# A change to a kernel

A Trainium2 kernel in raw Bass. Each change is traced through the code before it is run; then its result is given, and at the end why.

## The inputs

From the reference program:

~~~python
D_MODEL = 1024
BATCH = 1
SEQ = 128
DEPTH = 1
DEC_BATCH = 1
DEC_SEQ = 512
PAST_LEN = 128
GRID_W = 64
RMS_EPS = 1e-6
S5_WIDTH = D_MODEL // 2
S5_GROUP = 16
S5_GROUPS = S5_WIDTH // S5_GROUP
S5_STATE = 64
HG_HEADS = 4
HG_DK = 128
HG_DV = (D_MODEL // 2) // HG_HEADS
HG_WIDTH = HG_HEADS * HG_DV
HG_KW = HG_HEADS * HG_DK
HG_CHUNK = 64
N_EXPERTS = 16
N_GROUPS = 4
EXPERTS_PER_GROUP = N_EXPERTS // N_GROUPS
TOP_K = 2
D_FF = D_MODEL
MOE_BLOCK = 128
IN_COLS = S5_WIDTH + 3 * HG_KW + 2 * HG_WIDTH + 2 * D_MODEL
IN_SPLITS = (S5_WIDTH, S5_WIDTH + HG_KW, S5_WIDTH + 2 * HG_KW, S5_WIDTH + 3 * HG_KW,
             S5_WIDTH + 3 * HG_KW + HG_WIDTH, S5_WIDTH + 3 * HG_KW + 2 * HG_WIDTH,
             S5_WIDTH + 3 * HG_KW + 2 * HG_WIDTH + D_MODEL)
kernel_name = 'hybrid_s5_hgrn2_moe_diffusion_step'
~~~

The reference program's inputs, by name, type and shape:

~~~text
x_prompt: float32 [1, 128, 1024]
x_sample: float32 [1, 512, 1024]
state_s5_re: float32 [1, 1, 2, 32, 64]
state_s5_im: float32 [1, 1, 2, 32, 64]
state_hg: float32 [1, 1, 2, 4, 128, 128]
c: float32 [1, 1024]
c_ctx: float32 [1024]
w_ada: float32 [1, 1024, 6144]
b_ada: float32 [1, 6144]
norm1_w: float32 [1, 1024]
norm2_w: float32 [1, 1024]
w_in: float32 [1, 1024, 5120]
s5_lam_re: float32 [1, 2, 32, 64]
s5_lam_im: float32 [1, 2, 32, 64]
s5_log_step: float32 [1, 2, 32]
s5_b_re: float32 [1, 32, 64, 16]
s5_b_im: float32 [1, 32, 64, 16]
s5_c_re: float32 [1, 32, 16, 64]
s5_c_im: float32 [1, 32, 16, 64]
s5_d: float32 [1, 32, 16]
s5_w_glu: float32 [1, 512, 512]
s5_b_glu: float32 [1, 512]
hg_lb_logits: float32 [1, 2, 512]
hg_norm_w: float32 [1, 512]
w_br_s5: float32 [1, 512, 1024]
w_br_hg: float32 [1, 512, 1024]
w_out: float32 [1, 1024, 1024]
router_w: float32 [1024, 16]
router_b: float32 [16]
moe_w_gate: float32 [1, 16, 1024, 1024]
moe_w_up: float32 [1, 16, 1024, 1024]
moe_w_down: float32 [1, 16, 1024, 1024]
norm_f_w: float32 [1024]
~~~

## The kernel

This version passes the check below. Parts that the changes do not touch are left out, as marked.

~~~python
import itertools
import numpy as np
import concourse.bass as bass
from concourse import mybir
from contextlib import ExitStack
F32 = mybir.dt.float32
I32 = mybir.dt.int32
U8 = mybir.dt.uint8
ALU = mybir.AluOpType
ACT = mybir.ActivationFunctionType
AX = mybir.AxisListType
P = 128
D = 1024
KD = D // P
SAMPLE = 512
PROMPT = 128
TOK = SAMPLE + PROMPT
HALF = TOK // 2
CH = TOK // P
# ... lines 20 to 25 left out
GROUPS, STATE, GC = 32, 64, 16
# ... lines 27 to 32 left out
LEVELS = 7
SMALL_LEVELS = 5
# ... lines 35 to 40 stand in the diff
Y_ROWS = NBLK * MB
DFF = 1024
KF = DFF // P
STAGED = 10
# ... lines 45 to 61 left out
SMALL_COLS = _at
# ... lines 63 to 65 left out
def hybrid_step(nc, x_t, x_rows, pos_rows, small, const, masks, stream, w_out, norm_f, hg_state, router_w,
                w_gate, w_up, w_down, y_rows, s5_new, hg_new):
    ctx = ExitStack()
    with ctx:
        def sem(name):
            return ctx.enter_context(nc.semaphore(name))
        base = nc.sbuf_base
        base = (base + 63) // 64 * 64
        def at(name, offset, shape, dt=F32):
            return nc.alloc_sbuf_tensor_at(name, shape, dt, offset=base + offset)
        top = [0]
# ... lines 77 to 83 left out
        sm = put("small_params", [P, SMALL_COLS])
# ... lines 85 to 105 left out
        ring0 = top[0]
        ring = put("weight_ring", [P, RING, KD, P])
        qs0 = top[0]
# ... lines 109 to 123 left out
        end = top[0]
        top[0] = end + 2048
# ... lines 126 to 157 left out
        gates = at("gates", qs0 + 20480, [P, 2, 2, 2, HALF])
        mtmp = at("merge_tmp", qs0 + 30720, [P, 2, HALF])
        row_src = at("row_source", qs0 + 33280, [P, 64])
        row_out = at("row_out", qs0 + 33536, [64, P])
        a2_row = at("scale2_row", pool0, [P, 2, D])
        b2_row = at("shift2_row", pool0 + 8192, [P, 2, D])
        wo = at("w_out_sb", pool0 + 30720, [P, KD, D])
        xp = at("x_and_pos", pool0 + 63488, [P, 2, 2, D])
        x2 = at("x2", small_end, [P, CH, D])
        g2_row = at("gate2_row", ring0, [P, 2, D])
        nf_row = at("norm_f_row", ring0 + 8192, [P, D])
        g1_row = at("gate1_row", gone, [P, 2, D])
        h2 = at("h2", qs0 + 20480, [P, CH, D])
        h2_t = [at(f"h2_t{c}", ring0 + 12288 + 4096 * (c % 3), [P, KD, P]) for c in range(CH)]
# ... lines 172 to 178 stand in the diff
        ada_rows2 = [ada_rows, ada_rows_b]
        rt = at("router_tiles", gone, [P, 24, CH * EXPERTS])
        rcmp = at("router_compare", gone + 24 * 320, [P, 2, CH * EXPERTS * EPG])
        rint = at("router_ints", gone + 24 * 320 + 2560, [P, 80], I32)
        rw_scaled = at("router_w_scaled", end + 4096, [P, 2, KD, 32])
        rw_shift = at("router_w_shift", end + 6144, [P, KD, 2, EXPERTS])
        rbias = at("router_bias", end + 7168, [P, 2, EXPERTS])
        raw = at("router_raw", end + 7296, [P, CH, EXPERTS])
        part = at("router_parts", end + 7616, [P, 2, P])
        assert end + 7616 + 1024 <= top[0]
# ... lines 189 to 208 stand in the diff
        def pair(job):
            n = job % 3
            return ps[:, 2 * n:2 * n + 2, 0:HALF]
        def pair_flat(job):
            n = job % 3
            return ps[:, 2 * n:2 * n + 2, :]
        def bank(job):
            return ps[:, 6 + job % 2, :]
        u_dram = nc.dram_tensor("u_scratch", [4, P, BLK, NB], F32, kind="Internal").ap()
        g_dram = nc.dram_tensor("g_scratch", [GROUPS, GC, BLK, NB], F32, kind="Internal").ap()
        x_sorted = nc.dram_tensor("x_sorted", [X_ROWS, D], F32, kind="Internal").ap()
        rows_dram = nc.dram_tensor("rows_dram", [64, P], F32, kind="Internal").ap()
        y_sorted = nc.dram_tensor("y_sorted", [Y_ROWS, D], F32, kind="Internal").ap()
# ... lines 222 to 235 left out
        gu_in = [sem(f"gu_in{s}") for s in range(KF)]
        dn_in = [sem(f"dn_in{s}") for s in range(KF)]
        stage_in = [sem(f"stage_in{s}") for s in range(STAGED)]
        stage_full = sem("stage_full")
        slot_free = sem("slot_free")
        slot_filled = sem("slot_filled")
        gate_free = sem("gate_free")
        route_ready = sem("route_ready")
        gu_done = sem("gu_done")
        down_done = sem("down_done")
# ... lines 246 to 264 left out
        rw_in = sem("rw_in")
        rw_ready = sem("rw_ready")
# ... lines 267 to 273 stand in the diff
        got_in = [sem(f"got_in{s}") for s in range(CH)]
# ... lines 275 to 281 stand in the diff
        y_last_ready = sem("y_last_ready")
        summed = sem("summed")
# ... lines 284 to 303 left out
        xt_copied = sem("xt_copied")
        silu_ready = sem("silu_ready")
# ... lines 306 to 322 left out
        logit_in = sem("logit_in")
        sel_ready = sem("sel_ready")
# ... lines 325 to 331 stand in the diff
        for name, count in (("ada1a", 2), ("ss1", 1), ("ada1b", 2), ("u", 4), ("v", 5), ("gt", 8), ("x", 8), ("ff", 4), ("fb_a", 2),
                            ("mid", 34), ("head", 9), ("gate", 12), ("h2t", 10)):
# ... lines 334 to 337 left out
        for name, count in (("ada1", 1), ("k", 4), ("att", 33), ("o", 5),
                            ("rows", 1), ("br", 32), ("wo", 16), ("prefix", 1)):
            V[name] = n
            n += count
        def par(name):
            a, m = SMALL[name]
            return sm[:, a:a + m]
        def con(name):
            a, m = CONST[name]
            return cst[:, a:a + m]
        def bc(ap, axis, m):
# ... lines 349 to 355 stand in the diff
        Y_ZERO = (EXPERTS - 2) * MB
        ZEROED = 16 * ((X_ROWS + P - 1) // P + (Y_ROWS - Y_ZERO + P - 1) // P - 2)
        H2_JOBS = "T0 L0 T1 L1 T2 L2 T3 L3 T4 L4".split()
        def h2_job(kind, c):
            return A["h2t"] + H2_JOBS.index(kind + str(c))
        MID_JOBS = ("Y0 B2 Y1 B3 Y2 Q0 Y3 Q1 Q2 Q3 E0 G0 G1 E1 G2 G3 E2 E3 O0 E4 O1 E5 O2 E6 "
                    "F0 F1 F2 F3 O3 R0 R1 R2 R3 E7").split()
        def mid_job(kind, n):
            return A["mid"] + MID_JOBS.index(f"{kind}{n}")
# ... lines 365 to 388 left out
        def _(sp):
            sp.dma_start(sm[:, :], small).then_inc(small_in, 16)
# ... lines 391 to 410 left out
            sp.dma_start(nf_row[:, :], norm_f[0:1, :].partition_broadcast(P)).then_inc(norm_f_in, 16)
# ... lines 412 to 418 stand in the diff
            first_expert(range(0, 4))
# ... lines 420 to 431 left out
            def next_expert(n, staged):
                b = sp.value_load(rint[0:1, bass.ds(n + START, 1)], min_val=0, max_val=NBLK)
                e = sp.value_load(rint[0:1, bass.ds(n + EXPERT, 1)], min_val=0, max_val=EXPERTS - 1)
                for s in range(staged):
                    sp.wait_ge(slot_filled, n * STAGED + (s + 1 - STAGED))
# ... lines 437 to 462 stand in the diff
            second = sp.value_load(rint[0:1, EXPERT + 1:EXPERT + 2], min_val=0, max_val=EXPERTS - 1)
# ... lines 464 to 472 stand in the diff
            with sp.Fori(2, EXPERTS - 1) as n:
                next_expert(n, STAGED)
# ... lines 475 to 481 left out
        def dest(c, j):
            return rint[:, DEST + CH * j + c:DEST + 1 + CH * j + c]
# ... lines 484 to 490 left out
        def _(pool):
# ... lines 492 to 554 left out
            for c in range(CH):
                for j in range(2):
                    pool.indirect_dma_start(out=x_sorted, out_offset=bass.IndirectOffsetOnAxis(ap=dest(c, j), axis=0),
                                            in_=h2[:, c, :], in_offset=None).then_inc(x_scattered, 16)
            pool.sem_inc(y_copied, 1)
            pool.sem_inc(slot_filled, STAGED)
            pool.wait_ge(route_ready, 1)
            with pool.Fori(1, EXPERTS - 1) as n:
                b = pool.value_load(rint[0:1, bass.ds(n + START, 1)], min_val=0, max_val=NBLK)
                for s in range(STAGED):
                    f = s // 2
                    pool.wait_ge(stage_in[s], n * 16)
                    pool.sem_inc(stage_full, 1)
# ... lines 568 to 574 stand in the diff
            pool.sem_inc(blocks_done, 1)
            pool.wait_ge(blocks_done, 1)
            pool.wait_ge(slot_filled, (EXPERTS - 1) * STAGED)
            for c in range(CH):
                if c >= 2:
                    pool.wait_ge(got_used, c - 1)
                for j in range(2):
                    pool.indirect_dma_start(out=got[2 * (c % 2) + j], out_offset=None, in_=y_sorted,
                                            in_offset=bass.IndirectOffsetOnAxis(ap=dest(c, j), axis=0))\
                        .then_inc(got_in[c], 16)
        @block.scalar
        def _(act):
# ... lines 587 to 609 left out
            nc.scalar.activation(rms[:, :, :], pair(A["ss1"]), ACT.Ln, scale=1.0 / D, bias=eps).then_inc(rms_log, 1)
# ... lines 611 to 623 left out
            def halves(ap):
# ... lines 625 to 639 left out
            for n in range(8):
# ... lines 641 to 648 left out
                nc.scalar.activation(xh[:, SB + 1:NB + 1, c0:c0 + 8].rearrange("p s (a i) -> p a i s", a=2), two,
                                     ACT.Copy).then_inc(act_took, 1)
# ... lines 651 to 792 left out
            take_logit(4)
# ... lines 794 to 850 stand in the diff
                nc.scalar.activation(fsq[:, :], fin[c][:, :], ACT.Square, accum_out=rms2[:, 16 + c:17 + c])\
                    .then_inc(fss_sum, 1)
                act.wait_ge(fss_sum, c + 1)
                nc.scalar.activation(rms2[:, 24 + c:25 + c], rms2[:, 16 + c:17 + c], ACT.Sqrt, scale=1.0 / D, bias=eps)\
                    .then_inc(fss_ready, 1)
        @block.vector
        def _(dve):
            steps = [0]
            vec = nc.vector
            def note(ins):
                steps[0] += 1
                ins.then_inc(dve_step, 1)
# ... lines 863 to 870 left out
            def pos_add():
                xs = x_tt[:, :, 0:SAMPLE].rearrange("p k (r c) -> p k r c", c=64)
                row = bc(par("pos_row").rearrange("p (k r) -> p k r", r=8), 3, 64)
# ... lines 874 to 878 left out
            def norm2(c):
# ... lines 880 to 887 left out
                vec.tensor_tensor(h2[:, c, :], h2[:, c, :], b2_row[:, cv, :], ALU.add).then_inc(h2_ready, 1)
# ... lines 889 to 1052 left out
            vec.nop().then_inc(scan_done, 1)
# ... lines 1054 to 1115 left out
            def take_tiles():
                for a, (c0, c1) in enumerate(TILE_CHUNKS):
# ... lines 1118 to 1120 left out
                    for j in range(4):
                        rows, to = slice(TILE * j, TILE * j + TILE), TILE * (j ^ 1)
# ... lines 1123 to 1125 left out
            def take_halves():
                for a, (c0, c1) in enumerate(HALF_CHUNKS):
# ... lines 1128 to 1130 left out
                    for j in range(2):
                        rows, to = slice(64 * j, 64 * j + 64), 64 * (1 - j)
# ... lines 1133 to 1187 left out
            vec.nop().then_inc(y_s5_ready, 1)
# ... lines 1189 to 1203 left out
            vec.nop().then_inc(dec_ready, 1)
            for j in range(4):
                rows = slice(TILE * j, TILE * j + TILE)
# ... lines 1207 to 1209 left out
            vec.nop().then_inc(att_ready, 1)
# ... lines 1211 to 1217 left out
            vec.nop().then_inc(states_ready, 1)
# ... lines 1219 to 1245 left out
            vec.nop().then_inc(row_out_ready, 1)
# ... lines 1247 to 1285 left out
            vec.nop().then_inc(raw_logit, 1)
# ... lines 1287 to 1339 left out
            cnt, ov, inc, ob, start, after = (rt[:, n, 0:16] for n in (N_CNT, N_OV, N_INC, N_OB, N_START, N_AFTER))
# ... lines 1341 to 1358 left out
            done(vec.tensor_tensor(start, ob, place, ALU.add))
            note(vec.scalar_tensor_tensor(after, start, 1.0, ov, ALU.add, ALU.add))
            done(vec.scalar_tensor_tensor(tile3(N_ROW), bc(start, 1, CH), float(MB), tile3(N_POS), ALU.mult, ALU.add))
# ... lines 1362 to 1367 left out
            for j, n in enumerate((N_A, N_B)):
                done(vec.tensor_tensor(tile3(n), tile3(n), bc(rt[:, N_D5, 5 * j:5 * j + 5], 2, EXPERTS), ALU.is_equal))
# ... lines 1370 to 1375 stand in the diff
            done(vec.tensor_reduce(rt[:, N_T1, 0:NBLK], r1, AX.X, ALU.add))
            note(vec.tensor_copy(rint[:, 0:NBLK], rt[:, N_T1, 0:NBLK]))
            done(vec.tensor_tensor(sq2, bc(ids, 2, EXPERTS), bc(place, 1, EXPERTS), ALU.is_equal))
            done(vec.tensor_tensor(sq1, sq2, bc(start, 1, EXPERTS), ALU.mult))
            note(vec.tensor_reduce(turn, sq1, AX.X, ALU.add))
# ... lines 1381 to 1387 stand in the diff
            done(vec.tensor_scalar(rt[:, N_D5, 10:11], ob[:, 0:1], float(-MB), float(2 * MB), ALU.mult, ALU.add))
            vec.nop().then_inc(route_ready, 1)
            slots = bc(par("count")[:, 0:MB], 1, CH)
            hit1, hit2 = (rcmp[:, j, :].rearrange("p (c t) -> p c t", c=CH) for j in range(2))
            def last_places():
                done(vec.tensor_tensor(rt[:, N_A, 0:10], rt[:, N_D5, 0:10],
                                       rt[:, N_D5, 10:11].broadcast_to((P, 10)), ALU.add))
                note(vec.tensor_scalar(rt[:, N_A, 10:20], rt[:, N_A, 0:10], float(-MB), None, ALU.add))
            def last_hits(u):
                settle()
                note(vec.tensor_tensor(hit1, slots, bc(rt[:, N_A, 10 * u:10 * u + 5], 2, MB), ALU.is_equal))
                done(vec.tensor_tensor(hit2, slots, bc(rt[:, N_A, 10 * u + 5:10 * u + 10], 2, MB), ALU.is_equal))
                note(vec.tensor_tensor(hit1, hit1, bc(rt[:, N_GS, 20:25], 2, MB), ALU.mult))
                note(vec.tensor_tensor(hit2, hit2, bc(rt[:, N_GS, 25:30], 2, MB), ALU.mult))
            def last_pick(u):
                settle()
                note(vec.tensor_tensor(pick[:, u, :, 0, :], hit1, hit2, ALU.add))
                note(vec.tensor_tensor(pick[:, u, :, 1, :], hit1, hit2, ALU.add))
            last2 = dve.value_load(rint[0:1, LAST2:LAST2 + 1], min_val=EXPERTS - 2, max_val=NBLK - 2)
            def add_gathered(n):
# ... lines 1408 to 1410 left out
                row = got[2 * (c % 2) + j]
                if part == 0:
                    dve.wait_ge(got_in[c], 32)
                if part < 2:
                    note(vec.scalar_tensor_tensor(row, row, rt[:, N_GS, 20 + 5 * j + c:21 + 5 * j + c],
# ... lines 1416 to 1418 left out
                note(vec.tensor_tensor(x2[:, c, :], x2[:, c, :], row, ALU.add))
                if part == 3:
                    settle()
                    vec.nop().then_inc(got_used, 1)
            def take_last(u, cv):
                for half in range(2):
                    rows = slice(MB * half, MB * half + MB)
# ... lines 1426 to 1453 stand in the diff
                for _ in range(count):
                    add_gathered(added[0])
                    added[0] += 1
# ... lines 1457 to 1467 stand in the diff
                take_last(u, 1)
                dve.wait_ge(y_last_ready, 2 * u + 2)
                vec.nop().then_inc(y_copied, 1)
            for c in range(CH):
                dve.wait_ge(summed, c + 1)
                vec.tensor_tensor(fin[c][:, :].rearrange("p (a n) -> p a n", a=2), ps[:, 2 * (c % 2):2 * (c % 2) + 2, :],
# ... lines 1474 to 1478 left out
        def _(pe):
            mm = nc.tensor.matmul
# ... lines 1481 to 1520 left out
            def ada(job, t0, count):
                act_bank(job)
                for j in range(count):
                    w = tile(t0 + j)
                    for k in range(KD):
                        rows = slice(32 * (k % 4), 32 * (k % 4) + 32)
# ... lines 1527 to 1623 left out
            for n in range(4):
# ... lines 1625 to 1627 left out
                for jj in range(2):
                    j = 4 * (n // 2) + 2 * jj + g2
                    rows = slice(g2 * STATE, (g2 + 1) * STATE)
# ... lines 1631 to 1647 left out
            def s5_outputs(n):
# ... lines 1649 to 1656 left out
                for i in range(4):
                    pr = 4 * n + i
                    for ri in range(2):
                        for d in range(2):
                            col = d * 32 + ri * PAIRS + pr
                            for lo, hi in ((0, NB),) if d == 0 else ((0, SB), (SB, NB)):
                                for g2 in range(2):
                                    rows = slice(g2 * STATE, (g2 + 1) * STATE)
# ... lines 1665 to 1698 left out
            def select2(i):
# ... lines 1700 to 1702 left out
                nc.tensor.transpose(bank(job)[:, 0:P], ada_rows2[i % 2][:, 0:P], ident).then_inc(for_dve, 1)
            def out_gate(i, a):
                half_project(mid_job("O", i), T_G[i], a)
            def tile_products(name, keys, queries):
                for a, (c0, c1) in enumerate(TILE_CHUNKS):
                    job = att_job(name + str(a))
                    dve_bank(job)
                    for n, (c, h) in enumerate(itertools.product(range(c0, c1), range(HEADS))):
                        for j in range(4):
                            rows, cols = slice(TILE * j, TILE * j + TILE), slice(c * P + TILE * j, c * P + TILE * j + TILE)
# ... lines 1713 to 1723 left out
            def across(name, chunks, size):
                for a, (c0, c1) in enumerate(chunks):
                    job = att_job(name + str(a))
                    dve_bank(job)
                    for n, (c, h) in enumerate(itertools.product(range(c0, c1), range(HEADS))):
                        for j in range(P // size):
                            rows = slice(size * j, size * j + size)
# ... lines 1731 to 1774 left out
            tile_products("D", k_sum, q)
# ... lines 1776 to 1838 left out
            nc.tensor.transpose(bank(job)[0:64, 0:P], row_src[:, :], ident).then_inc(for_dve, 1)
# ... lines 1840 to 1859 left out
            pe.nop().then_inc(tile_used, owed[0])
# ... lines 1861 to 1918 left out
            mm(bank(job)[:, 0:80], con("before"), rt[:, 5, :], start=True, stop=True)
# ... lines 1920 to 2012 stand in the diff
                pe.wait_ge(y_last_ready, 2 * u + cv + 1)
                for half in range(2):
                    rows = slice(MB * half, MB * half + MB)
                    last = mm(ps[:, 2 * (c % 2) + half, :], pick_t[rows, u, c, :], y_last[rows, u, cv, :],
# ... lines 2017 to 2042 left out
        half = 1 << l
        masks[:, l] = (s // (2 * half) == t // (2 * half)) & (s // half != t // half)
    return cst, masks
def _positions():
# ... lines 2047 to 2051 left out
        return np.concatenate([np.sin(ang), np.cos(ang)], axis=-1).astype(np.float32)
    row, col = embed(SAMPLE // grid_w), embed(grid_w)
    full = np.concatenate([np.repeat(row, grid_w, axis=0), np.tile(col, (SAMPLE // grid_w, 1))], axis=-1)
    return row, col, full
def kernel(**inputs):
# ... lines 2057 to 2060 left out
    row, col, full = _positions()
# ... lines 2062 to 2068 left out
        at, n = SMALL[name]
# ... lines 2070 to 2092 left out
    fill("pos_row", row.T.reshape(4, P, 8).transpose(1, 0, 2).reshape(P, 32))
    fill("pos_col", col.T.reshape(4, P, 64).transpose(1, 0, 2).reshape(P, 256))
    fill("id16", np.tile(np.concatenate([np.eye(GC), np.zeros((GC, GC))]), (4, 1)))
    fill("count", np.arange(64)[None, :])
# ... lines 2097 to 2099 left out
    glu = glu.reshape(2, 2, P, 4, P).transpose(0, 2, 1, 3, 4).reshape(2, P, KD, P)
    br = np.concatenate([_tiles(a["w_br_s5"][0], KD), _tiles(a["w_br_hg"][0], KD)], axis=2)
    merge = np.stack([w_in[24:32], br, w_in[32:40]], axis=1).reshape(3 * KD, P, KD, P)
# ... lines 2103 to 2111 stand in the diff
        "pos_rows": full.reshape(SCH, P, D),
        "small": small,
        "const": cst,
        "masks": masks,
        "stream": stream,
        "w_out": a["w_out"][0].reshape(KD, P, D).transpose(1, 0, 2),
# ... lines 2118 to 2126 stand in the diff
    arrays, args = {}, []
    for name, x in ins.items():
        x = np.ascontiguousarray(x)
        arrays["in_" + name] = x
        args.append(nc.dram_tensor("in_" + name, x.shape, mybir.dt.from_np(x.dtype), kind="ExternalInput").ap())
    for name, shape in outs.items():
        args.append(nc.dram_tensor("out_" + name, shape, F32, kind="ExternalOutput").ap())
    hybrid_step(nc, *args)
    r = run_bass_kernel_spmd(nc, [arrays], core_ids=[0])
    y = np.asarray(r.results[0]["out_y_rows"]).reshape(TOK, D)
    s5 = np.asarray(r.results[0]["out_s5_new"]).reshape(2, STATE, 2, 2, PAIRS)
# ... lines 2138 to 2140 left out
~~~

## The check

Each version is built for the chip and then run in the instruction-level simulator with its race detector on. The run must end, and the outputs must be finite and agree with the reference within bounds. A version can fail by a data race, a semaphore race, a deadlock, NaN or inf, wrong values, a read of memory that it has not written, or a refusal by the build. The simulator fills memory that was never written with NaN and refuses most reads of bytes that still belong to an earlier tile.

## Change 1, to the kernel above

~~~diff
--- before.py
+++ after.py
@@ -35,6 +35,9 @@
 TILE = 32
 EXPERTS, EGROUPS, EPG = 16, 4, 4
 MB = 64
+SUB = MB // 2
+Q = 4
+QC = D // Q
 OVER = (2 * TOK - EXPERTS) // MB
 NBLK = EXPERTS + OVER
 X_ROWS = (NBLK + 2) * MB
@@ -172,7 +175,7 @@
         zero = at("zero", end, [P, 512])
         pick = at("last_tokens", ring0 + 17408, [P, 2, CH, 2, MB])
         pick0 = at("first_tokens", ring0 + 22528, [P, CH, MB])
-        pick_t = at("last_tokens_t", qs0, [P, 2, CH, P])
+        pick_t = at("last_tokens_t", end, [P, 2, CH, P])
         ada_rows = at("ada_rows", end, [P, GRP * P])
         assert base + end + 2048 <= nc.sbuf_usable_end
         ada_rows1 = [at(f"ada_rows1_{i}", pool0 + 2048 * i, [P, GRP * P]) for i in range(4)]
@@ -189,20 +192,22 @@
         rms2 = at("row_rms", gone + 24 * 320 + 2560 + 320, [P, 8 * CH])
         rw = at("router_w_sb", gone + 24 * 320 + 2560 + 512, [P, KD, EXPERTS])
         assert gone + 24 * 320 + 2560 + 512 + 512 <= small_end
-        w_slot = [at(f"expert_w{s}", end - s * 4096, [P, KD, P]) for s in range(3 * KF)]
-        x_blk = at("x_block", qs0, [P, 512])
-        x_blk_t = at("x_block_t", qs0 + 2048, [P, KD, MB])
-        act_t = at("act_t", qs0 + 4096, [P, KF, MB])
-        y_blk = at("y_block", qs0 + 6144, [P, 512])
-        silu = at("silu_tmp", qs0 + 8192, [P, 2, 256])
-        acts = at("activations", qs0 + 10240, [P, 2, 256])
+        w_pair = [at(f"expert_w{k}", end - (3 * k + 1) * 4096, [P, 2, D]) for k in range(KF)]
+        w_down_sb = [at(f"expert_down{j}", end - (3 * j + 2) * 4096, [P, D]) for j in range(KF)]
+        w_slot = [(w_pair[s // 3][:, 1, :], w_pair[s // 3][:, 0, :], w_down_sb[s // 3][:, :])[s % 3] for s in range(3 * KF)]
+        x_blk = at("x_block", qs0, [P, 2, QC])
+        x_blk_t = at("x_block_t", qs0 + 2048, [P, 2, KD, SUB])
+        act_t = at("act_t", qs0 + 4096, [P, KF, 2, SUB])
+        y_blk = at("y_block", qs0 + 6144, [P, 2, QC])
+        silu = at("silu_tmp", qs0 + 8192, [P, 2, QC])
+        acts = at("activations", qs0 + 10240, [P, 2, QC])
         y_last = at("y_last", qs0 + 12288, [P, 2, 2, 512])
         got = [at(f"gathered{i}", qs0 + 20480 + i * 4096, [P, D])[:, :] for i in range(4)]
         b_at = SMALL["b_re"][0]
         y_last_rows = y_last[:, :, :, :].rearrange("p u v n -> p (u v n)")
-        stage = [at("staged0", end + 4096, [P, D])[:, :], sm[:, b_at:b_at + D], at("staged2", ring0 + 12288, [P, D])[:, :],
+        stage = [at("staged0", end + 5120, [P, D])[:, :], sm[:, b_at:b_at + D], at("staged2", ring0 + 12288, [P, D])[:, :],
                  y_last_rows[:, 0:D], y_last_rows[:, D:2 * D], at("staged5", qs0 + 36864, [P, D])[:, :]] + got
-        assert end + 8192 <= top[0] and len(stage) == STAGED and qs0 + 40960 <= end - 23 * 4096
+        assert end + 9216 <= top[0] and len(stage) == STAGED and qs0 + 40960 <= end - 23 * 4096
         fin = [at(f"final{i}", pool0 + (10 + i) * 4096, [P, D]) for i in range(CH)]
         fsq = at("final_sq", pool0 + 15 * 4096, [P, D])
         ps = ctx.enter_context(nc.psum_tensor("ps", [P, 8, 512], F32))
@@ -267,7 +272,6 @@
         raw_logit = sem("raw_logit")
         x_blk_in = sem("x_blk_in")
         y_copied = sem("y_copied")
-        xt_done = sem("xt_done")
         y_stored = sem("y_stored")
         y_zeroed = sem("y_zeroed")
         blocks_done = sem("blocks_done")
@@ -275,7 +279,6 @@
         pick_ready = sem("pick_ready")
         pick0_ready = sem("pick0_ready")
         picked0 = sem("picked0")
-        picked0_copied = sem("picked0_copied")
         pick_turned = sem("pick_turned")
         pick_taken = sem("pick_taken")
         got_used = sem("got_used")
@@ -325,7 +328,7 @@
         c_zeroed = sem("c_zeroed")
         xs_ready = sem("xs_ready")
         prod_ready = sem("prod_ready")
-        act_turned = sem("act_turned")
+        half_done = sem("half_done")
         act_ready = sem("act_ready")
         n = 0
         A = {}
@@ -349,7 +352,7 @@
             shape = list(ap.shape)
             return ap.unsqueeze(axis).broadcast_to(tuple(shape[:axis] + [m] + shape[axis:]))
         ident, ones = con("ident"), con("ones")
-        TOTAL, DEST = NBLK, NBLK + 1
+        DEST = NBLK
         START = DEST + 2 * CH
         EXPERT = START + EXPERTS
         LAST2 = EXPERT + EXPERTS
@@ -412,7 +415,7 @@
             def first_expert(slots):
                 for n in slots:
                     f, kind = n // 3, n % 3
-                    sp.dma_start(w_slot[n][:, :, :], (w_gate, w_up, w_down)[kind][0, f, :, :, :])\
+                    sp.dma_start(w_slot[n], (w_gate, w_up, w_down)[kind][0, f, :, :])\
                         .then_inc(dn_in[f] if kind == 2 else gu_in[f], 16)
             sp.wait_ge(zeroed, ZEROED)
             sp.wait_ge(y_zeroed, 32)
@@ -437,26 +440,26 @@
                     load_staged(e, s)
                 load_rest(b, e, staged)
             def load_staged(e, s):
-                sp.dma_start(stage[s], (w_gate, w_up)[s % 2][bass.ds(e, 1), s // 2, :, :, :]
-                             .rearrange("a p k c -> p (a k c)")).then_inc(stage_in[s], 16)
+                sp.dma_start(stage[s], (w_gate, w_up)[s % 2][bass.ds(e, 1), s // 2, :, :]
+                             .rearrange("a p c -> p (a c)")).then_inc(stage_in[s], 16)
             def load_rest(b, e, staged):
                 sp.wait_ge(gu_done, b * KF + (staged // 2 + 1))
                 sp.sem_inc(gate_free, 1)
                 for f in range(staged // 2, KF):
                     if f > staged // 2:
                         sp.wait_ge(gu_done, b * KF + (f + 1))
-                    sp.dma_start(w_slot[3 * f][:, :, :], w_gate[bass.ds(e, 1), f, :, :, :]
-                                 .rearrange("a p k c -> p (a k) c")).then_inc(gu_in[f], 16)
-                    sp.dma_start(w_slot[3 * f + 1][:, :, :], w_up[bass.ds(e, 1), f, :, :, :]
-                                 .rearrange("a p k c -> p (a k) c")).then_inc(gu_in[f], 16)
+                    sp.dma_start(w_slot[3 * f], w_gate[bass.ds(e, 1), f, :, :]
+                                 .rearrange("a p c -> p (a c)")).then_inc(gu_in[f], 16)
+                    sp.dma_start(w_slot[3 * f + 1], w_up[bass.ds(e, 1), f, :, :]
+                                 .rearrange("a p c -> p (a c)")).then_inc(gu_in[f], 16)
                 if staged == 0:
                     for f in range(STAGED // 2):
                         sp.wait_ge(gu_in[f], 64)
                         sp.sem_inc(slot_filled, 2)
                 for f in range(KF):
                     sp.wait_ge(down_done, b * KF + (f + 1))
-                    sp.dma_start(w_slot[3 * f + 2][:, :, :], w_down[bass.ds(e, 1), f, :, :, :]
-                                 .rearrange("a p k c -> p (a k) c")).then_inc(dn_in[f], 16)
+                    sp.dma_start(w_slot[3 * f + 2], w_down[bass.ds(e, 1), f, :, :]
+                                 .rearrange("a p c -> p (a c)")).then_inc(dn_in[f], 16)
             sp.wait_ge(act_took, h2_job("L", CH - 1) + 1)
             sp.wait_ge(route_ready, 1)
             first_b = sp.value_load(rint[0:1, START + 1:START + 2], min_val=0, max_val=NBLK)
@@ -464,9 +467,10 @@
             for s in range(STAGED - 5):
                 load_staged(second, s)
             sp.wait_ge(x_scattered, 16 * 2 * CH)
-            sp.wait_ge(xt_done, 1)
-            for g in range(2):
-                sp.dma_start(x_blk[MB * g:MB * g + MB, :], x_sorted[MB:2 * MB, 512 * g:512 * g + 512]).then_inc(x_blk_in, 16)
+            for h in range(2):
+                sp.dma_start(x_blk[:, h, :], x_sorted[MB + SUB * h:MB + SUB * h + SUB, :].rearrange("t (q c) -> q t c", q=Q))\
+                    .then_inc(x_blk_in, 16)
+            sp.wait_ge(picked0, 1)
             for s in range(STAGED - 5, STAGED):
                 load_staged(second, s)
             load_rest(first_b, second, STAGED)
@@ -568,7 +572,7 @@
                     if s % 2 == 0:
                         pool.wait_ge(gu_done, b * KF + (f + 1))
                         pool.sem_inc(slot_free, 1)
-                    nc.gpsimd.tensor_copy(w_slot[3 * f + s % 2][:, :, :].rearrange("p k c -> p (k c)"), stage[s])\
+                    nc.gpsimd.tensor_copy(w_slot[3 * f + s % 2], stage[s])\
                         .then_inc(slot_filled, 1)
             stored = pool.value_load(rint[0:1, LAST2:LAST2 + 1], min_val=EXPERTS - 2, max_val=NBLK - 2)
             pool.wait_ge(y_stored, stored * 32 + 32)
@@ -794,57 +798,41 @@
             nc.scalar.activation(rms2[:, 33:34], eps, ACT.Sigmoid)
             act.wait_ge(raw_logit, 1)
             nc.scalar.activation(rt[:, 0, :], raw[:, :, :].rearrange("p c e -> p (c e)"), ACT.Sigmoid).then_inc(logit_in, 1)
-            def copy_x():
-                nc.scalar.activation(x_blk_t[:, :, :].rearrange("p (g j) t -> p g j t", g=2),
-                                     ps[:, 6, :].rearrange("p (j g t) -> p g j t", j=4, g=2), ACT.Copy).then_inc(xt_copied, 1)
             act.wait_ge(zeroed, ZEROED)
             act.wait_ge(y_zeroed, 32)
             act.sem_inc(y_stored, 32)
-            act.wait_ge(picked0, 1)
-            nc.scalar.activation(x_blk[:, :], ps[:, 5, :], ACT.Copy).then_inc(picked0_copied, 1)
-            act.wait_ge(xt_done, 1)
-            copy_x()
-            def take_gates(a):
-                nc.scalar.activation(silu[:, a, :], ps[:, 2 * a, 0:256], ACT.Silu).then_inc(silu_ready, 1)
-            def copy_act(a):
-                nc.scalar.activation(act_t[:, 4 * a:4 * a + 4, :].rearrange("p f t -> p (f t)"), ps[:, 5 + 2 * a, 0:256],
-                                     ACT.Copy).then_inc(act_ready, 1)
+            def take_gates(h):
+                nc.scalar.activation(silu[:, h, :], ps[:, h, QC:2 * QC], ACT.Silu).then_inc(silu_ready, 1)
             def load_x(row):
-                for g in range(2):
-                    act.dma_start(x_blk[MB * g:MB * g + MB, :], x_sorted[bass.ds(row, MB), 512 * g:512 * g + 512])\
+                for h in range(2):
+                    act.dma_start(x_blk[:, h, :], x_sorted[bass.ds(row + SUB * h, SUB), :].rearrange("t (q c) -> q t c", q=Q))\
                         .then_inc(x_blk_in, 16)
             act.wait_ge(route_ready, 1)
             last2 = act.value_load(rint[0:1, LAST2:LAST2 + 1], min_val=EXPERTS - 2, max_val=NBLK - 2)
             with act.Fori(0, NBLK) as i:
                 with act.If(i < last2):
-                    for a in range(2):
-                        act.wait_ge(gu_done, i * KF + (4 * a + 4))
-                        take_gates(a)
-                        act.wait_ge(act_turned, i * 2 + (a + 1))
-                        copy_act(a)
-                    act.wait_ge(xt_done, i + 2)
-                    copy_x()
+                    act.wait_ge(half_done, i + 1)
+                    take_gates(0)
+                    act.wait_ge(gu_done, i * KF + KF)
+                    take_gates(1)
+                    act.wait_ge(xt_copied, i + 2)
                     load_x(i * MB + 2 * MB)
                     act.wait_ge(y_copied, i + 2)
-                    for half in range(2):
-                        act.dma_start(y_sorted[bass.ds(i * MB, MB), 512 * half:512 * half + 512],
-                                      y_blk[MB * half:MB * half + MB, :]).then_inc(y_stored, 16)
+                    for h in range(2):
+                        act.dma_start(y_sorted[bass.ds(i * MB + SUB * h, SUB), :].rearrange("t (q c) -> q t c", q=Q),
+                                      y_blk[:, h, :]).then_inc(y_stored, 16)
                 act.nop()
             for u in range(2):
-                for a in range(2):
-                    act.wait_ge(gu_done, last2 * KF + (u * KF + 4 * a + 4))
-                    take_gates(a)
-                    act.wait_ge(act_turned, last2 * 2 + (2 * u + a + 1))
-                    copy_act(a)
-                act.wait_ge(xt_done, last2 + (u + 2))
-                copy_x()
-                load_x(last2 * MB + (u + 2) * MB)
-            act.wait_ge(x_blk_in, last2 * 32 + 96)
-            act.wait_ge(pick_turned, 1)
-            turned = pick_t[:, :, :, :].rearrange("p u c t -> p (u c t)")
-            nc.scalar.activation(turned[:, 0:512], ps[:, 7, :], ACT.Copy)
-            nc.scalar.activation(turned[:, 512:1024], ps[:, 5, :], ACT.Copy)
-            nc.scalar.activation(turned[:, 1024:1280], ps[:, 6, 0:256], ACT.Copy).then_inc(pick_taken, 1)
+                act.wait_ge(half_done, last2 + (u + 1))
+                take_gates(0)
+                act.wait_ge(gu_done, last2 * KF + (u * KF + KF))
+                take_gates(1)
+                if u == 0:
+                    act.wait_ge(pick_turned, 1)
+                    turned = pick_t[:, :, :, :].rearrange("p u c t -> p (u c t)")
+                    nc.scalar.activation(turned[:, 0:512], ps[:, 7, :], ACT.Copy)
+                    nc.scalar.activation(turned[:, 512:1024], ps[:, 5, :], ACT.Copy)
+                    nc.scalar.activation(turned[:, 1024:1280], ps[:, 6, 0:256], ACT.Copy).then_inc(pick_taken, 1)
             nc.scalar.activation(rms2[:, 32:33], eps, ACT.Sqrt)
             for c in range(CH):
                 act.wait_ge(x3_ready, c + 1)
@@ -1370,6 +1358,8 @@
                 done(vec.tensor_tensor(rt[:, n, :], rt[:, n, :], rt[:, N_W, :], ALU.mult))
                 done(vec.tensor_reduce(rt[:, N_GS, 20 + 5 * j:25 + 5 * j], tile3(n), AX.X, ALU.add))
             vec.tensor_copy(rint[:, DEST:DEST + 2 * CH], rt[:, N_D5, 0:10]).then_inc(dest_ready, 1)
+            dve.wait_ge(picked0, 1)
+            vec.transpose(x_blk_t[:, :, :, :].rearrange("p h k t -> p (h k t)"), ps[:, 5, :]).then_inc(xt_copied, 1)
             own = bc(par("count")[:, 0:NBLK], 2, EXPERTS)
             r1 = rcmp[:, :, :].rearrange("p a n -> p (a n)")[:, 0:NBLK * EXPERTS].rearrange("p (j e) -> p j e", j=NBLK)
             done(vec.tensor_tensor(r1, own, bc(after, 1, NBLK), ALU.is_ge))
@@ -1381,7 +1371,6 @@
             done(vec.tensor_tensor(sq2, sq2, bc(ids, 1, EXPERTS), ALU.mult))
             done(vec.tensor_reduce(key, sq2, AX.X, ALU.add))
             done(vec.tensor_reduce(ob[:, 0:1], after, AX.X, ALU.max))
-            note(vec.tensor_copy(rint[:, TOTAL:TOTAL + 1], ob[:, 0:1]))
             note(vec.tensor_copy(rint[:, EXPERT:EXPERT + EXPERTS], key))
             done(vec.tensor_scalar(rint[:, START:START + EXPERTS], turn, -1.0, None, ALU.add))
             note(vec.tensor_scalar(rint[:, LAST2:LAST2 + 1], ob[:, 0:1], -2.0, None, ALU.add))
@@ -1426,28 +1415,41 @@
                     last = vec.tensor_tensor(y_last[rows, u, cv, :], ps[rows, 4, :],
                                              g2_row[rows, cv, 512 * half:512 * half + 512], ALU.mult)
                 last.then_inc(y_last_ready, 1)
-            def take_prod(a):
-                vec.tensor_tensor(acts[:, a, :], silu[:, a, :], ps[:, 2 * a + 1, 0:256], ALU.mult).then_inc(prod_ready, 1)
-            for a in range(2):
-                dve.wait_ge(silu_ready, a + 1)
-                take_prod(a)
-                if a == 0:
+            def take_prod(h):
+                vec.tensor_tensor(acts[:, h, :], silu[:, h, :], ps[:, h, 0:QC], ALU.mult).then_inc(prod_ready, 1)
+            def turn_act(h):
+                vec.transpose(act_t[:, :, h, :], acts[:, h, :].rearrange("p (j l) -> p j l", l=SUB)).then_inc(act_ready, 1)
+            def turn_x():
+                vec.transpose(x_blk_t[:, :, :, :].rearrange("p h k t -> p (h k t)"),
+                              x_blk[:, :, :].rearrange("p h c -> p (h c)")).then_inc(xt_copied, 1)
+            for h in range(2):
+                dve.wait_ge(silu_ready, h + 1)
+                take_prod(h)
+                dve.wait_ge(prod_ready, h + 1)
+                turn_act(h)
+                if h == 0:
                     last_places()
-                last_hits(a)
-                last_pick(a)
+                last_hits(h)
+                last_pick(h)
             settle()
             vec.nop().then_inc(pick_ready, 1)
+            dve.wait_ge(x_blk_in, 32)
+            turn_x()
             dve.wait_ge(down_done, KF)
             dve.wait_ge(y_stored, 32)
-            vec.tensor_copy(y_blk[:, :], ps[:, 4, :]).then_inc(y_copied, 1)
+            vec.tensor_copy(y_blk[:, :, :].rearrange("p h c -> p (h c)"), ps[:, 4, :]).then_inc(y_copied, 1)
             with dve.Fori(1, NBLK) as i:
                 with dve.If(i < last2):
-                    for a in range(2):
-                        dve.wait_ge(silu_ready, i * 2 + (a + 1))
-                        take_prod(a)
+                    for h in range(2):
+                        dve.wait_ge(silu_ready, i * 2 + (h + 1))
+                        take_prod(h)
+                        dve.wait_ge(prod_ready, i * 2 + (h + 1))
+                        turn_act(h)
+                    dve.wait_ge(x_blk_in, i * 32 + 32)
+                    turn_x()
                     dve.wait_ge(down_done, i * KF + KF)
                     dve.wait_ge(y_stored, i * 32 + 32)
-                    vec.tensor_copy(y_blk[:, :], ps[:, 4, :]).then_inc(y_copied, 1)
+                    vec.tensor_copy(y_blk[:, :, :].rearrange("p h c -> p (h c)"), ps[:, 4, :]).then_inc(y_copied, 1)
                 dve.nop()
             added = [0]
             def add_some(count):
@@ -1457,11 +1459,16 @@
             dve.wait_ge(gate2_in, 16)
             for u, (ahead, beside, behind) in enumerate(((0, 0, 6), (3, 6, 5))):
                 add_some(ahead)
-                dve.wait_ge(silu_ready, last2 * 2 + (2 * u + 1))
-                take_prod(0)
-                add_some(beside)
-                dve.wait_ge(silu_ready, last2 * 2 + (2 * u + 2))
-                take_prod(1)
+                for h in range(2):
+                    dve.wait_ge(silu_ready, last2 * 2 + (2 * u + h + 1))
+                    take_prod(h)
+                    dve.wait_ge(prod_ready, last2 * 2 + (2 * u + h + 1))
+                    turn_act(h)
+                    if h == 0:
+                        add_some(beside)
+                if u == 0:
+                    dve.wait_ge(x_blk_in, last2 * 32 + 32)
+                    turn_x()
                 add_some(behind)
                 dve.wait_ge(down_done, last2 * KF + (u * KF + KF))
                 take_last(u, 0)
@@ -1920,93 +1927,90 @@
             mm(bank(job)[:, 80:160], ones, rt[:, 5, :], start=True, stop=True).then_inc(for_dve, 1)
             pe.wait_ge(h2_ready, CH)
             pe.wait_ge(pick0_ready, 1)
-            def turn_x():
-                for j in range(4):
-                    last = nc.tensor.transpose(ps[:, 6, j * P:(j + 1) * P], x_blk[:, j * P:(j + 1) * P], ident)
-                last.then_inc(xt_done, 1)
-            def gates(s):
-                half, kp = s // 4, s % 4
-                for k2 in range(2):
-                    for w in range(2):
-                        rows = w_slot[3 * s + w][:, :, :].rearrange("p k c -> p (k c)")
-                        for g in range(2):
-                            at_col = 512 * k2 + 256 * g
-                            last = mm(ps[MB * g:MB * g + MB, 2 * half + w, 0:256], x_blk_t[:, 2 * kp + k2, :],
-                                      rows[:, at_col:at_col + 256], start=(kp == 0 and k2 == 0), stop=(kp == 3 and k2 == 1))
-                last.then_inc(gu_done, 1)
-            def turn_act(a):
-                for j in range(2):
-                    last = nc.tensor.transpose(ps[:, 5 + 2 * a, j * P:(j + 1) * P], acts[:, a, j * P:(j + 1) * P], ident)
-                last.then_inc(act_turned, 1)
-            def down(f):
+            def gates(h, k):
+                for g in range(Q):
+                    last = mm(ps[SUB * g:SUB * g + SUB, h, :].rearrange("p (w c) -> p w c", w=2), x_blk_t[:, h, k, :],
+                              w_pair[k][:, :, QC * g:QC * g + QC], start=(k == 0), stop=(k == KD - 1))
+                if h == 1:
+                    last.then_inc(gu_done, 1)
+                elif k == KD - 1:
+                    last.then_inc(half_done, 1)
+            def down(h, j):
+                for g in range(Q):
+                    last = mm(ps[SUB * g:SUB * g + SUB, 4, QC * h:QC * h + QC], act_t[:, j, h, :],
+                              w_down_sb[j][:, QC * g:QC * g + QC],
+                              start=(j == 0), stop=(j == KF - 1))
+                if h == 1:
+                    last.then_inc(down_done, 1)
+            def down_both(j):
                 for half in range(2):
-                    last = mm(ps[MB * half:MB * half + MB, 4, :], act_t[:, 4 * (f // 4) + 2 * (f % 2) + f // 2 % 2, :],
-                              w_slot[3 * f + 2][:, 4 * half:4 * half + 4, :].rearrange("p k c -> p (k c)"),
-                              start=(f == 0), stop=(f == KF - 1))
+                    last = mm(ps[MB * half:MB * half + MB, 4, :], act_t[:, j, :, :].rearrange("p h t -> p (h t)"),
+                              w_down_sb[j][:, 512 * half:512 * half + 512],
+                              start=(j == 0), stop=(j == KF - 1))
                 last.then_inc(down_done, 1)
             pe.wait_ge(act_took, h2_job("L", CH - 1) + 1)
-            for c in range(CH):
-                for g in range(2):
-                    last = mm(ps[MB * g:MB * g + MB, 5, :], pick0[:, c, :], h2[:, c, 512 * g:512 * g + 512],
-                              start=(c == 0), stop=(c == CH - 1))
+            for h in range(2):
+                for c in range(CH):
+                    for q4 in range(Q):
+                        last = mm(ps[SUB * q4:SUB * q4 + SUB, 5, QC * h:QC * h + QC], pick0[:, c, SUB * h:SUB * h + SUB],
+                                  h2[:, c, QC * q4:QC * q4 + QC], start=(c == 0), stop=(c == CH - 1))
             last.then_inc(picked0, 1)
-            pe.wait_ge(picked0_copied, 1)
-            turn_x()
             pe.wait_ge(xt_copied, 1)
-            for s in range(KF):
-                pe.wait_ge(gu_in[s], 32)
-                gates(s)
-                if s == 4:
-                    pe.wait_ge(prod_ready, 1)
-                    turn_act(0)
-            for f in range(KF):
-                if f == 2:
-                    pe.wait_ge(prod_ready, 2)
-                    turn_act(1)
-                if f % 4 == 0:
-                    pe.wait_ge(act_ready, f // 4 + 1)
-                pe.wait_ge(dn_in[f], 16)
-                down(f)
-                if f == KF - 2:
-                    pe.wait_ge(x_blk_in, 32)
-                    turn_x()
+            for k in range(KD):
+                pe.wait_ge(gu_in[k], 32)
+                gates(0, k)
+            for k in range(KD):
+                gates(1, k)
+            for h in range(2):
+                pe.wait_ge(act_ready, h + 1)
+                for j in range(KF):
+                    if h == 0:
+                        pe.wait_ge(dn_in[j], 16)
+                    down(h, j)
             pe.wait_ge(route_ready, 1)
-            blocks = pe.value_load(rint[0:1, TOTAL:TOTAL + 1], min_val=EXPERTS, max_val=NBLK)
+            last2 = pe.value_load(rint[0:1, LAST2:LAST2 + 1], min_val=EXPERTS - 2, max_val=NBLK - 2)
+            def wait_gates(e, k):
+                if k < STAGED // 2:
+                    pe.wait_ge(slot_filled, e * STAGED + (2 * k + 2))
+                else:
+                    pe.wait_ge(gu_in[k], e * 32 + 32)
             with pe.Fori(1, NBLK) as i:
-                with pe.If(i < blocks):
+                with pe.If(i < last2):
                     e = pe.value_load(rint[0:1, bass.ds(i, 1)], min_val=0, max_val=EXPERTS - 1)
                     pe.wait_ge(xt_copied, i + 1)
-                    for s in range(KF):
-                        if s < STAGED // 2:
-                            pe.wait_ge(slot_filled, e * STAGED + (2 * s + 2))
-                        else:
-                            pe.wait_ge(gu_in[s], e * 32 + 32)
-                        gates(s)
-                        if s == 4:
-                            pe.wait_ge(prod_ready, i * 2 + 1)
-                            turn_act(0)
-                    for f in range(KF):
-                        if f == 2:
-                            pe.wait_ge(prod_ready, i * 2 + 2)
-                            turn_act(1)
-                        if f % 4 == 0:
-                            pe.wait_ge(act_ready, i * 2 + (f // 4 + 1))
-                        pe.wait_ge(dn_in[f], e * 16 + 16)
-                        if f == 0:
-                            pe.wait_ge(y_copied, i + 1)
-                        if f == KF // 2:
-                            pe.wait_ge(x_blk_in, i * 32 + 32)
-                        down(f)
-                        if f == KF // 2:
-                            turn_x()
+                    for k in range(KD):
+                        wait_gates(e, k)
+                        gates(0, k)
+                    for k in range(KD):
+                        gates(1, k)
+                    pe.wait_ge(act_ready, i * 2 + 1)
+                    pe.wait_ge(y_copied, i + 1)
+                    for j in range(KF):
+                        pe.wait_ge(dn_in[j], e * 16 + 16)
+                        down(0, j)
+                    pe.wait_ge(act_ready, i * 2 + 2)
+                    for j in range(KF):
+                        down(1, j)
                 pe.nop()
-            pe.wait_ge(pick_ready, 1)
-            pe.wait_ge(xt_copied, blocks + 1)
-            pe.nop()
-            for n in range(2 * CH):
-                last = nc.tensor.transpose(ps[:, (7, 5, 6)[n // 4], (n % 4) * P:(n % 4 + 1) * P],
-                                           pick[:, n // CH, n % CH, :, :].rearrange("p a t -> p (a t)"), ident)
-            last.then_inc(pick_turned, 1)
+            for u in range(2):
+                e = pe.value_load(rint[0:1, bass.ds(last2 + u, 1)], min_val=0, max_val=EXPERTS - 1)
+                pe.wait_ge(xt_copied, last2 + (u + 1))
+                for k in range(KD):
+                    wait_gates(e, k)
+                    gates(0, k)
+                for k in range(KD):
+                    gates(1, k)
+                if u == 0:
+                    pe.wait_ge(pick_ready, 1)
+                    for n in range(2 * CH):
+                        last = nc.tensor.transpose(ps[:, (7, 5, 6)[n // 4], (n % 4) * P:(n % 4 + 1) * P],
+                                                   pick[:, n // CH, n % CH, :, :].rearrange("p a t -> p (a t)"), ident)
+                    last.then_inc(pick_turned, 1)
+                pe.wait_ge(act_ready, last2 * 2 + (2 * u + 2))
+                pe.wait_ge(y_copied, last2 + (u + 1))
+                for j in range(KF):
+                    pe.wait_ge(dn_in[j], e * 16 + 16)
+                    down_both(j)
             pe.wait_ge(pick_taken, 1)
             def add_last(c, u):
                 cv = 0 if c < SCH else 1
@@ -2103,9 +2107,8 @@
     mid = [ada[16:20], glu[0:1], ada[20:24], glu[1:2], ada[24:32], w_in[20:21], ada[32:36], w_in[21:22], ada[36:40],
            w_in[22:23], ada[40:44], w_in[23:24], ada[44:48]]
     stream = np.concatenate([ada[0:16], w_in[0:4], w_in[16:20], w_in[8:16], w_in[4:8]] + mid + [merge], axis=0)
-    def expert_cols(w):
-        halves = w.reshape(EXPERTS, 4, 2, P, 2, 512).transpose(0, 4, 1, 3, 2, 5)
-        return np.ascontiguousarray(halves).reshape(EXPERTS, KF, P, KD, P)
+    def expert_rows(w):
+        return np.ascontiguousarray(w.reshape(EXPERTS, Q, KD, SUB, D).transpose(0, 2, 1, 3, 4)).reshape(EXPERTS, KF, P, D)
     ins = {
         "x_t": x_all.T.reshape(KD, P, TOK).transpose(1, 0, 2),
         "x_rows": x_all.reshape(CH, P, D),
@@ -2118,9 +2121,9 @@
         "norm_f": a["norm_f_w"].reshape(1, D),
         "hg_state": a["state_hg"][0, 0],
         "router_w": a["router_w"].reshape(KD, P, EXPERTS).transpose(1, 0, 2),
-        "w_gate": expert_cols(a["moe_w_gate"][0]),
-        "w_up": expert_cols(a["moe_w_up"][0]),
-        "w_down": a["moe_w_down"][0].reshape(EXPERTS, KF, P, KD, P),
+        "w_gate": expert_rows(a["moe_w_gate"][0]),
+        "w_up": expert_rows(a["moe_w_up"][0]),
+        "w_down": expert_rows(a["moe_w_down"][0]),
     }
     outs = {"y_rows": (CH, P, D), "s5_new": (P, SLOT), "hg_new": (2, HEADS, P, P)}
     nc = bacc.Bacc("TRN2", target_bir_lowering=False, num_devices=1)
~~~

### Trace

1. Hunks, in order.
 - Constants `SUB`=32, `Q`=4, `QC`=256.
 - `pick_t` moves from `qs0` to `end`.
 - Expert weights become `w_pair[k]` and `w_down_sb[j]`; `x_blk`, `x_blk_t`, `act_t`, `y_blk` are reshaped; `staged0` moves to `end + 5120`.
 - Semaphores `xt_done`, `picked0_copied`, `act_turned` go; `half_done` comes. `TOTAL` goes.
 - SP: weight DMAs lose one dim; the block-1 `x_blk` load uses `t (q c) -> q t c`. Pool: copies take flat slots.
 - ACT: gates per 32-token half (banks 0 and 1); no turning copies; `pick_t` copies move inside `u == 0`.
 - DVE: 32x32 transposes make `x_blk_t` and `act_t`.
 - PE: `gates(h, k)`, `down(h, j)`, `down_both`; the last two blocks are peeled; pick transposes move into `u == 0`. Host: `expert_rows`.

2. Weight bytes. `w_pair[k]` starts at `end - (3k+1)*4096` and holds 8192 bytes. For k=0 it spans end-4096 to end+4096: up is `[:, 0, :]`, gate is `[:, 1, :]` at end..end+4096. `w_down_sb[0]` is at end-8192 and `w_pair[1]` at end-16384..end-8192. No two weight slots overlap. `w_slot[0]` is the gate half, `w_slot[1]` the up half, which agrees with `(w_gate, w_up, w_down)[kind]`.

3. Is the matmul algebra right? `expert_rows` puts row (q, k, l) at slot k, partition 32q+l. `x_blk` has partition 32q+t and column c of quarter q. A blockwise 32x32 transpose gives partition 32q+l and column (h, k, t) with feature q*256+32k+l. That matches. `gates` writes up to `ps[:, h, 0:256]` and gate to 256:512; `take_gates` reads `QC:2 * QC` and `take_prod` reads `0:QC`. It closes. `act_t[:, j, h, :]` receives feature q*256+32j+l, matching `w_down_sb[j]`.

4. Accumulation bits. `gates` writes all 512 columns of bank h per quadrant in one group. `down(0, ·)` finishes its eight j before `down(1, 0)` has `start=True` in bank 4, so cleared bits belong to a finished sum; data stays. The same holds for `picked0` in bank 5, h outer and c inner. Output starts 0, 32, 64 and 96 are legal column tiles. It closes.

5. New vector operands. The transpose of `ps[:, 5, :]` reads PSUM and writes SBUF; the Vector engine may read PSUM, and the skill's Vector page gives it 32x32 blocks, which is the layout wanted here. The `x_sorted` views have shape (4, 32, 256) against `x_blk[:, h, :]` of (128, 256): equal element counts, 128 partitions in dim 0 on the SBUF side. Whether the builder takes the unequal ranks is not shown.

6. Counts.
 - `xt_copied`: 1 from `picked0`, one for block 0, one for each i in 1..last2-1, one at u=0: total last2+2. PE waits `last2 + (u + 1)`, at most last2+2. ACT waits `i + 2`, met by block i's `turn_x`.
 - `x_blk_in`: SP gives 32, ACT 32 per i below last2: 32+32*last2. DVE's final wait is `last2 * 32 + 32`. Met.
 - `y_copied`: Pool 1, blocks 0..last2-1 one each: last2+1; u=0 needs last2+1. DVE's `nop` after `take_last` gives last2+2 for u=1. Met.
 - `act_ready`: two per block; u=1 waits last2*2+4. Met. `half_done` is one per block. No cycle appears.

7. Reuse within a block. `turn_x` overwrites `x_blk_t` after `silu_ready` of h=1, which follows `gu_done` of all eight k, so all gates have read it. `act_t` is rewritten for i+1 after DVE passed `down_done, i * KF + KF`. Bank 0 of block i+1 is written after PE's wait on both `act_ready`, which follow both products. These close.

8. `staged0` now spans end+5120..end+9216. It was moved clear of `pick_t`, whose size is 2*5*128*4 = 5120 bytes: end..end+5120. The assert needs top[0] at or above end+9216; the allocations that set it are left out.

9. Is the new place of `pick_t` dead when it is written? Its first 4096 bytes are exactly `w_pair[0][:, 1, :]`, the gate weights of k=0. ACT writes them at u=0:
 `nc.scalar.activation(turned[:, 0:512], ps[:, 7, :], ACT.Copy)` covers end..end+2048, the second copy end+2048..end+4096, after `act.wait_ge(pick_turned, 1)`. PE raises `pick_turned` after its u=0 gates. So block last2's reads are safe.
 At u=1 PE runs `gates(0, 0)` and `gates(1, 0)`, each reading `w_pair[k][:, :, QC * g:QC * g + QC]` with k=0, including the gate half. The bytes are live.

10. Could the u=1 read be ordered after or before the copies? PE's u=1 waits are `xt_copied, last2 + 2` (DVE `turn_x`, resting on `silu_ready` and `x_blk_in`), `slot_filled`, `gu_in[k]` and, from u=0, `pick_ready`, `act_ready, last2 * 2 + 2`, `y_copied` and `dn_in[j]`. The silus precede the copies in ACT's stream, so none of these follows the copies. PE waits for `pick_taken` only after both u. In the other direction, ACT waits only `pick_turned` before writing; the next `half_done` wait is after the copies. Nothing orders ACT's writes with PE's u=1 reads.

11. Does the reload of slot 0 save it? If the last two blocks belong to different positions, position 15 loads slot 0. `load_rest` releases it at `gu_done >= b * KF + ...` with b the preceding block, which for a one-block last expert is last2. The call for position 15 is left out, but a refill of either kind released by that `gu_done` is likely not ordered with ACT's copies: for a one-block last expert PE raises it in its u=0 gates, before `pick_turned`, and waits for the refill only at u=1. A refill after the copies destroys `pick_t`, which `add_last` reads later; copies after it destroy weights. If both blocks share an expert, no refill comes and the weights are lost.

12. Does u=0 perhaps never coincide with such a use? The u loop is unconditional and runs twice, so the u=1 gates always read slot 0. The overlap does not depend on routing.

13. Ranking. Steps 3 to 7 close. Steps 5 and 8 leave a smaller doubt about the build. Steps 9 to 12 give a conflict on every run: ACT's writes of `pick_t` against PE's reads of `w_pair[0]`, or against the refill, unordered. Values would go wrong too, but the race detector meets the unordered pair during the run, before outputs are compared. The forecast is a data race in SBUF.

Verdict before the run: it fails with a data race (chance of passing: 7 in 100).

### Result

The version read memory that it had not written, or went out of bounds.

~~~text
RuntimeError: Attempt to read data for sbuf tensor expert_w0_150 (id: 107) accessed memory that's potentially conflicting with
  - last_tokens_t_134 (line 78, 
~~~

## Trying a fix

Step 9 already found this: expert_w0 in the message is `w_pair[0]`, last_tokens_t is `pick_t`, which line 78 (`at`) allocates; the message is cut there. `pick_t` needs 5120 bytes dead from u=0 on: end+4096..end+9216, under `staged0`, whose last Pool read precedes `pick_turned`.

~~~diff
--- before.py
+++ after.py
@@ -176,5 +176,5 @@
         pick = at("last_tokens", ring0 + 17408, [P, 2, CH, 2, MB])
         pick0 = at("first_tokens", ring0 + 22528, [P, CH, MB])
-        pick_t = at("last_tokens_t", end, [P, 2, CH, P])
+        pick_t = at("last_tokens_t", end + 4096, [P, 2, CH, P])
         ada_rows = at("ada_rows", end, [P, GRP * P])
         assert base + end + 2048 <= nc.sbuf_usable_end
~~~

`w_pair[0]` ends at end+4096, where `pick_t` now starts. Position 14's `slot_filled` wait for 150 puts every `staged0` copy before PE's u=0 transposes and ACT's writes, and position 15 is not staged, as the `staged == 0` branch makes likely. The router tiles there are finished. The assert for end+9216 covers the new end. A live left-out tile near end+8640, or a fault after u=0 that never ran, remains the risk. Chance of passing: 85 in 100.

The patched version passed the check.

The run confirms that `pick_t` at `end + 4096` cures the overlap with `w_pair[0]`; the patched version was not run on a chip. It adds no wait and gives up no part of the change: the picks are still turned at `u == 0`. The unchanged assert for `end + 9216` covers the new end. That position 15 is not staged and that the router tiles are finished rest partly on left-out lines.

## Why change 1 failed

The deciding rule is the checker's, stated under The check: most reads of bytes still belonging to another tile are refused. Before the change, `pick_t` lay at `qs0`, clear of the weights, and its copies came after all blocks.

A chip would be harmed too (not run): the code orders nothing between these copies and the later weight reads or a refill, so turned picks can serve as gate weights.

The trace in hindsight. Steps 9 to 12 reached the right bytes, copies and later reads. Step 13 went wrong: "the race detector meets the unordered pair during the run, before outputs are compared". It compared the detector only with the output comparison and did not rank it against the checker's stated refusal to read bytes that belong to another tile.

After raising `pick_turned`, PE still runs eight `down_both` calls, sixteen matmuls of 512 columns, before the `u == 1` gates, while ACT has three copies to do. The copies therefore likely land first, and the next weight read meets foreign bytes whether or not a race is also reported.

Step 8 left the space doubt open; the patched version keeps `assert end + 9216 <= top[0]` and builds, so that closes.

To carry over. When a diff moves or reshapes a tile placed by offset, compute its byte range and those of the tiles near it, and find the last use of each tile that shares bytes with it. If another tile's write can reach those bytes before a later read, weigh the checker's ownership refusal as well as a race.
